# A change to a kernel

A Trainium2 kernel in raw Bass. Each change is traced through the code before it is run; then its result is given, and at the end why.

## The inputs

From the reference program:

~~~python
D_MODEL = 1024
BATCH = 1
SEQ = 512
DEPTH = 1
DEC_BATCH = 1
DEC_SEQ = 64
PAST_LEN = 512
CHUNK = 64
N_META = 16
QBLOCK = 128
EPS = 1e-6
D_SSM = 2 * D_MODEL
SSM_HEAD_DIM = 64
SSM_HEADS = D_SSM // SSM_HEAD_DIM
SSM_GROUPS = 8
SSM_HPG = SSM_HEADS // SSM_GROUPS
D_STATE = 128
CONV_W = 4
D_CONV = D_SSM + 2 * SSM_GROUPS * D_STATE
ATTN_HEADS = 16
ATTN_HEAD_DIM = 64
D_ATTN = ATTN_HEADS * ATTN_HEAD_DIM
D_FF = 2816
OFF_XBC = D_SSM
OFF_DT = OFF_XBC + D_CONV
OFF_Q = OFF_DT + SSM_HEADS
OFF_K = OFF_Q + D_ATTN
OFF_V = OFF_K + D_ATTN
OFF_F = OFF_V + D_ATTN
OFF_GS = OFF_F + ATTN_HEADS
OFF_GA = OFF_GS + D_MODEL
D_IN_PROJ = OFF_GA + D_MODEL
kernel_name = 'fox_ssd_gated_hybrid_stream'
~~~

The reference program's inputs, by name, type and shape:

~~~text
x_prompt: float32 [1, 512, 1024]
x_sample: float32 [1, 64, 1024]
cache_k: float32 [1, 1, 512, 16, 64]
cache_v: float32 [1, 1, 512, 16, 64]
cache_logf: float32 [1, 1, 512, 16]
state_ssm: float32 [1, 1, 32, 64, 128]
state_conv: float32 [1, 1, 3, 4096]
meta_tokens: float32 [16, 1024]
norm_ffn1: float32 [1, 1024]
ffn1_w_in: float32 [1, 1024, 5632]
ffn1_w_out: float32 [1, 2816, 1024]
norm_mix: float32 [1, 1024]
w_in: float32 [1, 1024, 11312]
conv_w: float32 [1, 4, 4096]
conv_b: float32 [1, 4096]
dt_bias: float32 [1, 32]
a_log: float32 [1, 32]
d_skip: float32 [1, 32]
f_bias: float32 [1, 16]
ssm_norm: float32 [1, 2048]
w_br_ssm: float32 [1, 2048, 1024]
w_br_attn: float32 [1, 1024, 1024]
w_out: float32 [1, 1024, 1024]
norm_ffn2: float32 [1, 1024]
ffn2_w_in: float32 [1, 1024, 5632]
ffn2_w_out: float32 [1, 2816, 1024]
norm_final: float32 [1024]
~~~

## The kernel

This version passes the check below. Parts that the changes do not touch are left out, as marked.

~~~python
from contextlib import ExitStack, contextmanager
import concourse.bass as bass
from concourse import mybir
F32 = mybir.dt.float32
F32R = mybir.dt.float32r
BF16 = mybir.dt.bfloat16
ALU = mybir.AluOpType
ACT = mybir.ActivationFunctionType
AX = mybir.AxisListType
P = 128
D = 1024
SAMPLE = 64
META = 16
SEQ = 512
PROMPT = META + SEQ
TOK = SAMPLE + PROMPT
PAST = 512
KT = D // P
FF = 2816
HEADS = 16
# ... lines 21 to 31 left out
OFF_F = OFF_V + D
OFF_GS = OFF_F + HEADS
OFF_GA = OFF_GS + D
# ... lines 35 to 37 left out
TILES = 5
# ... lines 39 to 41 left out
PC_CONVW, PC_CONVB, PC_NORM, PC_SSMN, PC_STATE, PC_END = 0, 128, 160, 192, 208, 304
# ... lines 43 to 49 left out
class Count:
    def __init__(self, start=0):
        self.n, self.i, self.per = start, None, 0
    def __call__(self, more=0):
        v = self.n + more
        return v if self.i is None or self.per == 0 else self.i * self.per + v
    def up(self, k=1):
        self.n += k
        return self()
@contextmanager
def looped(eng, iters, counts, pers):
    base = [c.n for c in counts]
    with eng.Fori(0, iters) as i:
        for c, p in zip(counts, pers):
            c.i, c.per = i, p
        yield i
        moved = [c.n - b for c, b in zip(counts, base)]
        assert moved == list(pers), (moved, list(pers))
    for c, b, p in zip(counts, base, pers):
        c.i, c.per, c.n = None, 0, b + p * iters
class Stream:
    def __init__(self):
        self.duo = Count()
        self.uses = [Count(), Count()]
        self.out = Count(KT)
        self.act = Count(KT)
        self.dve = Count()
    def all(self):
# ... lines 78 to 86 stand in the diff
STAGES = JOBS + 2
def pieces(duos, ahead=0):
    return [("lin", n, t, ahead, ()) for n in duos for t in range(OUTS[MID[n]])]
def flat(steps):
    for step in steps:
        if step[0] == "lin":
            yield from (inner for _, inner in step[4])
        yield step
QUARTERS = {1: [(0, 0), (0, 2), (0, 3), (0, 5)], 2: [(0, 3), (0, 6), (1, 1), (1, 3)], TILES: [(0, 2), (1, 2), (2, 2), (3, 2)]}
def with_splits(steps):
    out = []
    for step in steps:
        if step[0] == "lin":
            n, t = step[1:3]
            quarters = tuple((3 * k + 2, ("split", n, c, t)) for c, (at, k) in enumerate(QUARTERS[OUTS[MID[n]]]) if at == t)
            step = step[:4] + (tuple(sorted(quarters + step[4], key=lambda inner: inner[0])), )
        out.append(step)
    return out
def first_pieces(ahead, within=lambda n, t: ()):
    order = []
    for piece in pieces([0, 1, 2], ahead):
# ... lines 108 to 114 left out
def ssd_window(duos, g):
    before = {
        0: [("prep", g), ("convA", g, 3, 0), ("convB", g, 2, 0), ("cst", g), ("convB", g, 3, 0)],
        6: [("rows", 1, 0)] * (g == 0),
        7: [("convA", 1, 0, 0), ("convA", 1, 1, 0)] * (g == 0),
        8: [("convB", 1, 0, 0), ("convA", 1, 2, 0), ("convB", 1, 1, 0)] * (g == 0) + [("fetch",)] * (g == 1),
    }
# ... lines 122 to 130 left out
    order = []
    for at, piece in enumerate(pieces(duos)):
        order += before.get(at, []) + [piece[:4] + (tuple((3 * k + 2, inner) for k, inner in within.get(at, ())),)]
    return with_splits(order)
def heads_window():
    half = 0
    taken = {}
    for (n, t), more in zip([(0, 2), (0, 3), (0, 4), (1, 0), (1, 1), (2, 0), (2, 1)], (4, 6, 6, 8, 8, 8, 4)):
        room = 3 * KT // (1 if (n, t) != (2, 1) else 2)
        taken[n, t] = tuple(((m // 2 * 2 + 2) * room // more - (1 if m % 2 else 2), ("half", half + m)) for m in range(more))
        half += more
    assert half == 2 * STAGES
    taken[0, 0] = ((11, ("enter",)), )
    taken[2, 1] += ((20, ("leave",)), )
# ... lines 145 to 156 stand in the diff
    return i * MID_OUTS + (KT + 1 + OUT_AT[n] + t + 1)
def conv_in(i, g, j):
    return freed(i, 3 * g + 1 + j // 2, j % 2)
def conv_tile(i, g, j):
    return i * 4 + (2 * g + j) if j < 2 else i * 2 + (2 * KT + (j - 2) * GROUPS + g)
def score_span(t):
    before = PAST if t == 0 else t * P - SAMPLE
    return before, before + ROWS[t]
def key_blocks(t):
    return TILES if t == 0 else t + 1
def fox_ssd_hybrid_kernel(nc, x_prompt, x_sample, cache_k, cache_v, cache_logf, state_ssm, state_conv,
# ... lines 168 to 173 left out
    with ctx:
        def sb(name, shape, dt=F32, scope=ctx):
            return scope.enter_context(nc.sbuf_tensor(name, shape, dt))
        def sem(name):
            return ctx.enter_context(nc.semaphore(name))
        h_spill = nc.dram_tensor("h_spill", [P, KT * TOK], F32).ap()
        oa_spill = nc.dram_tensor("oa_spill", [KT, P, TOK], F32).ap()
        os_spill = nc.dram_tensor("os_spill", [2 * KT, P, TOK], F32).ap()
# ... lines 182 to 187 left out
        xah = sb("xah", [P, KT, TOK], F32R)
        xal = sb("xal", [P, KT, TOK], F32R)
# ... lines 190 to 197 left out
        tokt = sb("tokt", [P, TILES, P])
        scanm = sb("scanm", [48, TOK])
        ps = ctx.enter_context(nc.psum_tensor("ps", [P, 8 * BANK], F32))
        passed = sem("passed")
        def bank(b, n, rows=P, at=0):
            return ps[0:rows, b * BANK + at:b * BANK + at + n]
        def halves(b, rows=P):
# ... lines 205 to 219 stand in the diff
            tcol = sb("tcol", [48, 8], F32, s)
            tx = sb("tx", [48, TOK], F32, s)
            tb = sb("tb", [48, TOK], F32, s)
            tsteps = sb("tsteps", [48, TOK], F32, s)
            tsum = sb("tsum", [48, TOK], F32, s)
            tdec = sb("tdec", [32, TOK], F32, s)
            tstack = sb("tstack", [P, TOK], F32, s)
# ... lines 227 to 231 left out
            lft = sb("lft", [P, TILES, 64], F32, s)
            one16 = sb("one16", [16, PAST], F32, s)
        with ExitStack() as s:
            qz = sb("qz", [P, 4, TOK], F32, s)
            kT = sb("kT", [P, 2, TOK], F32, s)
            vt = sb("vt", [P, TILES, 256], F32, s)
# ... lines 238 to 250 left out
            with ExitStack() as g:
# ... lines 252 to 260 left out
                yg = sb("yg", [P, TILES, 256], F32, g)
# ... lines 262 to 266 left out
                yT = sb("yT", [P, 2, TOK], F32, g)
                cst = yT[0:3, :, 0:512]
            with ExitStack() as g:
                bias = sb("bias", [P, 2, PAST + P + PROMPT], F32, g)
                p0 = sb("p0", [P, PAST + P], F32, g)
                pp = sb("pp", [P, 2, TOK], F32, g)
                pt = sb("pt", [P, 2, TILES * P], F32, g)
                kcr = pt[:, :, :].rearrange("p a b -> p (a b)")[:, 0:PAST * 2].rearrange("p (a c) -> p a c", a=4)
                otok = sb("otok", [P, TILES, 256], F32, g)
                ktok = sb("ktok", [P, TILES, 256], F32, g)
                oT = pp
                mx = sb("mx", [P, 4], F32, g)
# ... lines 279 to 286 stand in the diff
        par_in, consts, par_T, par_ready = sem("par_in"), sem("consts"), sem("par_T"), sem("par_ready")
        raw_ready = [sem("raw_ready0"), sem("raw_ready1")]
        hi_ready, split_done = sem("hi_ready"), sem("split_done")
        lin_out, act_free, dve_free = sem("lin_out"), sem("act_free"), sem("dve_free")
        gated, full_ready, xhi_ready, x_ready = sem("gated"), sem("full_ready"), sem("xhi_ready"), sem("x_ready")
# ... lines 292 to 296 left out
        heads_left, ssd_left = sem("heads_left"), sem("ssd_left")
# ... lines 298 to 314 left out
        stage_in = [sem("stage_in0"), sem("stage_in1")]
# ... lines 316 to 318 left out
        win1, wout1, winp = rows_of(ffn1_w_in), rows_of(ffn1_w_out), rows_of(w_in)
        win2, wout2 = rows_of(ffn2_w_in), rows_of(ffn2_w_out)
        wbs, wba, wo = rows_of(w_br_ssm), rows_of(w_br_attn), rows_of(w_out)
# ... lines 322 to 327 left out
        X_MIX = KT + FF // P + KT
        SPLITS_MIX = FF // P + 3 * 4 + 2
        block = ctx.enter_context(nc.Block())
        @block.sync
        def _(sp):
            st = Stream()
            def load(slot, parts):
                sp.wait_ge(split_done, st.duo(PRIMED - 1))
                for dst, src in parts:
                    sp.dma_start(dst, src).then_inc(raw_ready[slot], 16)
                st.duo.up()
                st.uses[slot].up()
            def r(slot, k0, k1, c0, c1):
                return raw[:, slot, k0:k1, c0:c1]
            def wide(s, w, c):
                load(s, [(r(s, 0, 4, 0, 256), w[:, 0:4, bass.ds(c, 256)]),
                         (r(s, 4, KT, 0, 256), w[:, 4:KT, bass.ds(c, 256)])])
# ... lines 345 to 347 left out
            def ffn(win, wout, slots):
                for t0, nt in THIRDS:
                    with looped(sp, nt // 2, st.all(), [2, 1, 1, 0, 0, 0]) as i:
                        for n, s in enumerate(slots):
                            pair(s, win, i * 256 + (t0 + n) * P, FF)
                    with looped(sp, 2, st.all(), [2, 1, 1, 0, 0, 0]) as i:
                        for n, s in enumerate(slots):
                            c, m = i * 512 + n * 256, nt // 2
                            load(s, [(r(s, 0, m, 0, 256), wout[:, t0:t0 + m, bass.ds(c, 256)]),
                                     (r(s, m, nt, 0, 256), wout[:, t0 + m:t0 + nt, bass.ds(c, 256)])])
            ffn(win1, wout1, (0, 1))
# ... lines 359 to 366 stand in the diff
                elif kind == "x":
                    wide(s, winp, i * 512 + (OFF_XBC + g * 256))
                elif kind == "bc":
                    pair(s, winp, i * 256 + (OFF_XBC + D_SSM + g * P), GROUPS * NSTATE)
                elif kind in ("q0", "q1"):
                    c = bass.ds(i * 256 + (OFF_Q + P * (kind == "q1")), P)
# ... lines 373 to 380 stand in the diff
                b, hd = hh % 2, i * 4 + hh
                for q in range(2):
                    sp.dma_start(bias[64 * q:64 * q + 64, b, 0:PAST + P],
                                 bias0_rows[bass.ds(hd, 1), q, :].to_broadcast([64, PAST + P])).then_inc(bias_in[b], 16)
                sp.dma_start(bias[:, b, PAST + P:], biasp_rows[bass.ds(hd, 1), :].to_broadcast([P, PROMPT]))\
                    .then_inc(bias_in[b], 16)
            def store_rows(to_sample, to_prompt, c, src, s):
                to_s = to_sample[0, 0].rearrange("t h d -> t (h d)")[:, bass.ds(c, 256)]
                to_p = to_prompt[0, 0].rearrange("t h d -> t (h d)")[:, bass.ds(c, 256)]
                sp.dma_start(to_s, src[0:64, 0, :]).then_inc(s, 16)
                sp.dma_start(to_p[0:64], src[64:128, 0, :]).then_inc(s, 16)
                sp.dma_start(to_p[64:448].rearrange("(t p) c -> p t c", p=P), src[:, 1:4, :]).then_inc(s, 16)
                sp.dma_start(to_p[448:528], src[0:80, 4, :]).then_inc(s, 16)
            def mid(now, steps):
# ... lines 395 to 402 stand in the diff
                        i = now + step[2]
                        sp.wait_ge(seg_ready, i * 10 + (PRIMED + 5 * g))
                        sp.wait_ge(dec_ready, i * 2 + (PRIMED + g))
                        sp.wait_ge(sraw_T, i * 2 + (PRIMED + g))
                        sp.dma_start(brow[:, :, :], acs_rows[bass.ds(i * 8 + 4 * g, 4), :].partition_broadcast(P))\
                            .then_inc(brow_in, 16)
                        sp.dma_start(sraw[:, :, :], state_rows(state_ssm, i * 2 + g)).then_inc(sraw_in, 16)
                    elif kind == "cst":
                        sp.wait_ge(cst_ready, i * 2 + (PRIMED + g + 1))
                        for k, dst in enumerate((conv_sample[0, 0], conv_prompt[0, 0])):
                            for c0, n, off in ((0, 256, i * 512 + 256 * g), (256, P, i * 256 + (D_SSM + P * g)),
                                               (384, P, i * 256 + (D_SSM + D + P * g))):
                                sp.dma_start(dst[:, bass.ds(off, n)], cst[:, k, c0:c0 + n]).then_inc(cst_out, 16)
                    elif kind == "s4":
                        sp.wait_ge(yT_ready, i * 4 + (PRIMED + 2 * g + 2))
                        sp.dma_start(os_spill[bass.ds(i * 4 + 2 * g, 2)].rearrange("j p t -> p j t"), yT[:, :, :])\
                            .then_inc(yT_out, 16)
                        sp.wait_ge(sto_ready, i * 2 + (PRIMED + g + 1))
                        for k, dst in enumerate((ssm_sample, ssm_prompt)):
# ... lines 422 to 431 left out
                    elif kind == "cache":
                        sp.wait_ge(act_free, i * MID_OUTS + (KT + 1 + OUT_AT[7]))
# ... lines 434 to 436 left out
                    elif kind == "half" and g in (10, 20):
# ... lines 438 to 440 left out
                    elif kind == "leave":
                        sp.wait_ge(oT_ready, i * 2 + (PRIMED + 2))
                        sp.dma_start(oa_spill[bass.ds(i * 2, 2)].rearrange("j p t -> p j t"), oT[:, :, :]).then_inc(oT_out, 16)
# ... lines 444 to 446 left out
                        sp.sem_inc(heads_left, 1)
            for n in range(3):
                load_mid(0, n)
            sp.wait_ge(heads_left, 1)
            mid(0, FIRST_STEPS)
# ... lines 452 to 462 stand in the diff
                sp.wait_ge(fin_ready, f)
                sp.dma_start(y_prompt[0, 48:432, c].rearrange("(t p) c -> p t c", p=P), ytok[:, 1:4, c]).then_inc(y_out, 16)
                sp.dma_start(y_sample[0, :, c], ytok[0:64, 0, c]).then_inc(y_out, 16)
                sp.dma_start(y_prompt[0, 0:48, c], ytok[80:128, 0, c]).then_inc(y_out, 16)
                sp.dma_start(y_prompt[0, 432:512, c], ytok[0:80, 4, c]).then_inc(y_out, 16)
            sp.wait_ge(y_out, 128)
        @block.gpsimd
        def _(pool):
            chain = Count()
# ... lines 472 to 474 left out
            def settle():
                pool.sem_inc(passed, 1)
            pool.sem_inc(z_used, PRIMED)
            for half in range(2):
                c = slice(512 * half, 512 * half + 512)
                if half:
                    pool.wait_ge(lin_out, 4)
                for dst, src in ((xin[0:64, 0, :], x_sample[0, :, c]), (xin[64:80, 0, :], meta_tokens[:, c]),
# ... lines 483 to 485 left out
                    pool.dma_start(dst, src).then_inc(x_in[half], 16)
# ... lines 487 to 506 left out
            pool.dma_start(h_spill, F1["h"][:, :, :].rearrange("p k t -> p (k t)")).then_inc(h_out, 16)
            pool.wait_ge(h_out, 16)
            pool.wait_ge(x_ready, X_MIX)
            for dst, src in ((clf[:, :, :], cache_logf[0, 0].rearrange("(a p) h -> p a h", p=P)),
# ... lines 511 to 513 left out
                pool.dma_start(dst, src).then_inc(t_in, 16)
# ... lines 515 to 533 left out
            pool.sem_inc(heads_left, 1)
            nsplit, hparts = Count(SPLITS_MIX), Count()
            def split_quarter(slot, c, cols):
                if c < 3:
                    pool.wait_ge(hi_part, hparts.up())
                else:
                    pool.wait_ge(hi_ready, nsplit.up())
# ... lines 541 to 543 left out
                if c == 3:
                    ins.then_inc(split_done, 1)
            def mid(now, steps):
                for step in flat(steps):
# ... lines 548 to 550 left out
                    if kind == "lin" and MID[g] == "z":
# ... lines 552 to 555 left out
                        pool.wait_ge(act_free, freed(i, step[1], t))
# ... lines 557 to 559 left out
                    elif kind == "lin" and MID[g] == "x" and step[2] == 0:
# ... lines 561 to 563 left out
                        settle()
# ... lines 565 to 569 left out
                    elif kind == "s1":
# ... lines 571 to 576 left out
                        for dst, src in ((xd, tokt[0:m, t, bass.ds(hs + 32, 4)]), (xdd, tokt[0:m, t, bass.ds(hs + 64, 4)]),
                                         (xsk, dsk[0:m, bass.ds(hs, 4)])):
                            last = pool.tensor_tensor(dst[0:m, b, :].rearrange("p (h c) -> p h c", h=4), xv,
                                                      src.unsqueeze(2).to_broadcast([m, 4, HD]), ALU.mult)
                        last.then_inc(xd_ready, 1)
                    elif kind == "fetch":
# ... lines 583 to 595 stand in the diff
                        settle()
                        pool.dma_start(G2["full"][:, b, :], src[bass.ds(i * 2 + (t0 + b), 1)].rearrange("o p t -> p (o t)"))\
                            .then_inc(stage_in[b], 16)
                n += KT
            pool.wait_ge(x_ready, n + KT)
            pool.dma_start(G2["h"][:, :, :].rearrange("p k t -> p (k t)"), h_spill).then_inc(h_back, 16)
        @block.scalar
        def _(act):
            st = Stream()
            chain, full, sq, rinvs, summed = Count(), Count(), Count(), Count(), Count()
            xhi = Count()
# ... lines 607 to 611 left out
            def split(slot, free_at, cols=256):
                act.wait_ge(raw_ready[slot], split_uses(slot))
                act.wait_ge(lin_out, free_at)
                act.activation(wh[:, slot, :, 0:cols], raw[:, slot, :, 0:cols], ACT.Copy).then_inc(hi_ready, 1)
            def split_quarter(slot, c, free_at, cols):
                if c == 0:
                    act.wait_ge(raw_ready[slot], split_uses(slot))
                    act.wait_ge(lin_out, free_at)
                k = slice(2 * c, 2 * c + 2)
                act.activation(wh[:, slot, k, 0:cols], raw[:, slot, k, 0:cols], ACT.Copy).then_inc(hi_ready if c == 3 else hi_part, 1)
# ... lines 622 to 625 left out
            def norm(dst):
# ... lines 627 to 633 left out
                act.activation(G["rs"][:, :], G["rs"][:, :], ACT.Sqrt).then_inc(rs_ready, 1)
                if dst is None:
                    return
                with looped(act, KT // 2, [full], [2]) as i:
                    for b in range(2):
                        act.wait_ge(full_ready, full(1))
                        act.activation(dst[:, bass.ds(i * 2 + b, 1), :], G["full"][:, b:b + 1, :], ACT.Copy).then_inc(xhi_ready, 1)
                        full.up()
            def ffn(slots, last=False):
                for t0, nt in THIRDS:
                    with looped(act, nt // 2, st.all() + [full], [2, 1, 1, 4, 0, 0, 2]) as i:
                        for n, s in enumerate(slots):
                            split(1 - s, st.out())
                            st.duo.up()
                            act.wait_ge(lin_out, st.out.up(2))
                            act.wait_ge(full_ready, full())
                            act.activation(in_halves(G["act"][:, :]), halves(4 * n), ACT.Silu).then_inc(gated, 1)
                            act.wait_ge(full_ready, full(1))
                            act.activation(G["xbh"][:, bass.ds(i * 2 + n, 1), :], G["full"][:, n:n + 1, :], ACT.Copy)\
                                .then_inc(xhi_ready, 1)
# ... lines 654 to 664 left out
            G = F1
            for dst, src in (
# ... lines 667 to 675 left out
                act.dma_start(dst, src).then_inc(par_in, 16)
# ... lines 677 to 679 left out
            act.activation(wh[:, 0], raw[:, 0], ACT.Copy).then_inc(hi_ready, 1)
            act.wait_ge(par_T, 1)
            act.activation(par[:, :], bank(7, PC_END), ACT.Copy).then_inc(par_ready, 1)
            act.wait_ge(par_ready, 1)
            act.mul(parh[:, :], par[:, 0:PC_NORM], 0.5).then_inc(par_ready, 1)
            for f in range(KT):
                act.wait_ge(lin_out, f + 1)
                act.activation(G["h"][:, f, :], bank(2 * (f % 3), TOK), ACT.Copy).then_inc(act_free, 1)
            act.wait_ge(act_free, KT)
# ... lines 689 to 697 left out
            act.wait_ge(lin_out, st.out.up())
            act.activation(in_halves(tx[:, :]), halves(0, 48), ACT.Copy).then_inc(act_free, 1)
# ... lines 700 to 713 left out
            act.activation(lft[0:80, 4, 0:48], lt[0:80, 4, 0:48], ACT.Copy).then_inc(t_act, 1)
            def stage(i, n):
                k = n - 1
                if 0 <= k < JOBS:
# ... lines 718 to 722 left out
                    act.activation(pt[:, k % 2, :].rearrange("p (b q) -> p b q", b=TILES)[:, 0:nb, 0:m],
                                   bank(6, TILES * P).rearrange("p (b q) -> p b q", b=TILES)[:, 0:nb, 0:m],
                                   ACT.Copy).then_inc(pt_ready, 1)
# ... lines 726 to 733 left out
            def mid(now, steps):
                for step in flat(steps):
# ... lines 736 to 740 left out
                    elif kind == "lin":
# ... lines 742 to 744 left out
                        act.wait_ge(lin_out, st.out.up())
                        if k == "z":
                            zb = (g + t) % 2
                            if steps is FIRST_STEPS and t == 0:
                                act.wait_ge(heads_left, 1)
                            act.wait_ge(z_used, i * 10 + (PRIMED + 5 * g + t - 1))
                            act.activation(zt[0:m, zb, :], bank(b, 256, m), ACT.Tanh, scale=0.5)
                            act.activation(zr[0:m, zb, :], bank(b, 256, m), ACT.Copy).then_inc(act_free, 1)
                        elif k in ("x", "bc"):
                            j = t + (2 if k == "bc" else 0)
# ... lines 755 to 757 left out
                            act.activation(xp[:, j, CS_:CS_ + SAMPLE], bank(b, SAMPLE), ACT.Copy)
                            act.activation(xp[:, j, CP_:CP_ + HALF - SAMPLE], bank(b, HALF - SAMPLE, at=SAMPLE), ACT.Copy)
                            act.activation(xp[:, j, CP_ + HALF - SAMPLE:CW], bank(b + 1, HALF), ACT.Copy).then_inc(act_free, 1)
                        elif k == "v":
                            act.activation(vt[0:m, t, :], bank(b, 256, m), ACT.Copy).then_inc(act_free, 1)
                        elif k in ("q0", "q1"):
# ... lines 764 to 769 stand in the diff
                        if t == OUTS[k] - 1:
                            st.duo.up()
                    elif kind == "prep":
                        act.wait_ge(sraw_T, i * 2 + (PRIMED + g + 1))
                        act.wait_ge(yo_ready, i * 10 + (PRIMED + 5 * g))
                        act.wait_ge(s_ready, i * 10 + (PRIMED + 5 * g))
                        act.activation(sini[:, :], bank(6, 256), ACT.Copy).then_inc(sini_ready, 1)
# ... lines 777 to 779 left out
                        act.activation(dec[:, :, 4], brow[:, :, TOK - 1], ACT.Exp).then_inc(dec_ready, 1)
                    elif kind == "convA":
                        i, j = now + step[3], step[2]
                        act.wait_ge(hist_ready, i * 2 + (g + 1))
                        act.wait_ge(act_free, conv_in(i, g, j))
                        act.wait_ge(cv_done, i * 8 + (PRIMED + 4 * g + j - 1))
                        col = conv_tile(i, g, j)
                        act.activation(cvt[:, j % 2, :], xp[:, j, 0:CO], ACT.Identity, scale=parh[:, bass.ds(col, 1)],
                                       bias=parh[:, bass.ds(col + PC_CONVB, 1)]).then_inc(tap0_ready, 1)
                    elif kind == "convB":
# ... lines 790 to 792 left out
                        act.activation(th[:, :], cvt[:, j % 2, :], ACT.Tanh).then_inc(tanh_ready, 1)
                    elif kind == "cst":
                        act.wait_ge(cst_T, i * 2 + (PRIMED + g + 1))
                        if g == 0:
                            act.wait_ge(heads_left, i + 1)
                        else:
                            act.wait_ge(yT_out, i * 32 + 16)
                        act.activation(cst[:, :, :], bank(6, 1024, 3).rearrange("p (k c) -> p k c", k=2), ACT.Copy).then_inc(cst_ready, 1)
                    elif kind == "s1":
# ... lines 802 to 805 left out
                        act.activation(xbt[0:m, b, :], bank(4, 384, m), ACT.Copy).then_inc(xb_ready, 1)
# ... lines 807 to 814 left out
                    elif kind == "s3":
# ... lines 816 to 818 left out
                        for j, b in enumerate((6, 4)):
# ... lines 820 to 822 left out
                            act.activation(yT[:, j, :], bank(b, TOK), ACT.Copy,
                                           scale=par[:, bass.ds(i * 4 + (PC_SSMN + 2 * g + j), 1)]).then_inc(yT_ready, 1)
                    elif kind == "s4":
# ... lines 826 to 828 left out
                        act.activation(sto[:, :, :].rearrange("p a b -> p (a b)"), bank(6, 512), ACT.Copy).then_inc(sto_ready, 1)
                    elif kind == "enter":
                        act.wait_ge(ssd_left, i + 1)
                        for n in range(3):
                            act.wait_ge(ktok_T, i * 3 + (n + 1))
                            m, t1 = ROWS[2 * n], min(2 * n + 2, TILES)
                            act.activation(ktok[0:m, 2 * n:t1, :].rearrange("p t c -> p (t c)"), bank(4 + n, 256 * (t1 - 2 * n), m),
                                           ACT.Copy).then_inc(ktok_ready, 1)
                    elif kind == "cache":
                        for p in range(2):
                            act.wait_ge(kc_T, i * 2 + (p + 1))
                            act.activation(kcT[:, p, :], bank(7 - 3 * p, PAST), ACT.Copy).then_inc(kc_ready, 1)
                    elif kind == "leave":
# ... lines 842 to 871 stand in the diff
                loads = part < 2
                with looped(act, 2, st.all() + stage, [2, 1, 1, 4, 0, 4] + [2 * loads, 2 * loads]) as i:
                    for n, s in enumerate((1, 0)):
                        split(1 - s, st.out())
                        st.duo.up()
                        for u in range(2):
# ... lines 878 to 880 left out
                            if loads:
                                x_upper(dst, m, u)
                            elif dst is not None:
                                act.wait_ge(dve_free, PRIMED + 3 * KT + st.dve())
                                act.activation(dst[:, bass.ds(m, 1), :], G["h"][:, bass.ds(m, 1), :], ACT.Copy).then_inc(xhi_ready, 1)
            act.wait_ge(dve_free, PRIMED + 7 * KT)
            act.wait_ge(x_ready, X_MIX + 4 * KT)
            norm(xah)
# ... lines 889 to 891 left out
            for f in range(KT):
# ... lines 893 to 895 left out
                act.activation(ytok[0:80, 4, f * P:(f + 1) * P], pv[0:80, 4, :], ACT.Copy).then_inc(fin_ready, 1)
        @block.vector
        def _(dve):
            st = Stream()
            chain, full, xhi, summed, nsplit = Count(), Count(), Count(), Count(PRIMED), Count()
# ... lines 901 to 905 left out
            def split(slot, cols=256):
                dve.wait_ge(hi_ready, nsplit.up())
                dve.tensor_tensor(wl[:, slot, :, 0:cols], raw[:, slot, :, 0:cols], wh[:, slot, :, 0:cols].bitcast(F32), ALU.subtract)\
                    .then_inc(split_done, 1)
            def x_lower(dst, k, src, hi):
                dve.wait_ge(xhi_ready, xhi.up())
                dve.tensor_tensor(dst[:, bass.ds(k, 1), :], src, hi[:, bass.ds(k, 1), :].bitcast(F32), ALU.subtract)\
                    .then_inc(x_ready, 1)
            def norm(which, split_it=True):
                dve.wait_ge(sq_summed, summed.up(KT))
                link(dve.tensor_scalar(in_halves(G["rs"][:, :]), halves(0), 1.0 / D, EPS, ALU.mult, ALU.add))
                dve.reciprocal(G["rs"][:, :], G["rs"][:, :]).then_inc(rinv_ready, 1)
                dve.wait_ge(rs_ready, roots.up())
                def scaled(i, k):
                    dve.scalar_tensor_tensor(out=G["full"][:, k % 2, :], in0=G["h"][:, bass.ds(i * 2 + k, 1), :].rearrange("p o t -> p (o t)"),
                                             scalar=par[:, bass.ds(i * 2 + (PC_NORM + KT * which + k), 1)],
                                             in1=G["rs"][:, :], op0=ALU.mult, op1=ALU.mult).then_inc(full_ready, 1)
# ... lines 923 to 931 left out
                with looped(dve, KT // 2 - 1, [full, xhi], [2, 2]) as i:
                    for b in range(2):
                        x_lower(xal, i * 2 + b, G["full"][:, b:b + 1, :], xah)
                        dve.wait_ge(x_ready, xhi())
# ... lines 936 to 938 left out
            def add_to_h(m, b, again):
                dve.wait_ge(lin_out, st.out.up())
# ... lines 941 to 946 left out
            def ffn(slots, last=False):
                for t0, nt in THIRDS:
                    with looped(dve, nt // 2, st.all() + [full, xhi, nsplit, hid], [2, 1, 1, 4, 0, 0, 2, 2, 2, 2]) as i:
                        for n, s in enumerate(slots):
# ... lines 951 to 955 left out
                            dve.tensor_tensor(in_halves(G["full"][:, n, :]), in_halves(G["act"][:, :]), halves(4 * n + 2), ALU.mult)\
                                .then_inc(full_ready, 1)
                            full.up()
                            dve.wait_ge(full_ready, full())
# ... lines 960 to 976 left out
            G = F1
# ... lines 978 to 985 left out
            dve.wait_ge(act_free, KT + 1)
# ... lines 987 to 1015 left out
            def stage(i, n):
# ... lines 1017 to 1036 left out
            def mid(now, steps):
                for step in flat(steps):
# ... lines 1039 to 1063 left out
                    elif kind == "s1":
# ... lines 1065 to 1068 left out
                        if tau == 0:
                            dve.wait_ge(heads_left, i + 1)
# ... lines 1071 to 1082 left out
                    elif kind == "s2":
# ... lines 1084 to 1086 left out
                        if t == 0:
# ... lines 1088 to 1094 left out
                            dve.tensor_copy(spr[:, 0, :], bank(7, 256, at=256)).then_inc(s_ready, 1)
# ... lines 1096 to 1108 left out
                        dve.tensor_tensor(y2[0:m, :], bank(6, 256, m, at=256), xsk[0:m, tau % 2, :], ALU.add).then_inc(y_used, 1)
# ... lines 1110 to 1116 left out
                    elif kind == "s3":
# ... lines 1118 to 1123 left out
                            ins = dve.reciprocal(a, a)
                        ins.then_inc(rv_ready, 1)
                        dve.wait_ge(rt_ready, i * 2 + (g + 1))
                        for t in range(TILES):
                            a = yg[0:ROWS[t], t, :]
                            ins = dve.tensor_scalar(a, a, ssq[0:ROWS[t], t:t + 1], None, ALU.mult)
# ... lines 1130 to 1147 stand in the diff
                    dve.wait_ge(h_back, 16)
                with looped(dve, 2, [nsplit, xhi, st.out, st.dve, chain], [2, 4 * (part < 3), 4, 4, 4 * (part in (1, 2))]) as i:
                    for n, s in enumerate((1, 0)):
                        split(1 - s)
                        for u in range(2):
                            m, b = i * 4 + (2 * n + u), 2 * (2 * n + u)
                            if part == 3:
                                add_to_h(m, b, False)
                                continue
                            dve.wait_ge(lin_out, st.out.up())
                            hm = in_halves(G["h"][:, bass.ds(m, 1), :].rearrange("p o t -> p (o t)"))
                            gt = in_halves(gates[:, bass.ds(m + 8 * (part > 0), 1), :].rearrange("p o t -> p (o t)"))
                            to = hm if part == 0 else in_halves(G["act"][:, :])
                            if part:
                                dve.wait_ge(dve_free, st.dve(PRIMED))
                            ins = dve.scalar_tensor_tensor(out=to, in0=gt, scalar=1.0, in1=halves(b), op0=ALU.add, op1=ALU.mult)
                            if part:
# ... lines 1165 to 1170 left out
                            src = G["h"][:, bass.ds(m, 1), :] if part == 2 else G["full"][:, u:u + 1, :]
# ... lines 1172 to 1178 left out
        def _(pe):
            st = Stream()
            nsq, xr, full, hid = Count(), Count(), Count(), Count()
            for s in (sq_summed, cst_T, sraw_T, st_ready, yo_ready, yd_ready, yT_T, sf_T, fin_T):
                pe.sem_inc(s, PRIMED)
            def duo_split():
                pe.wait_ge(split_done, st.duo(PRIMED + 1))
                st.duo.up()
            def unit(slot, j, xh, xl, nk, b, before_last=None, between=lambda at: None, tiles_after=None):
                for k in range(nk):
                    if tiles_after is not None:
                        pe.wait_ge(x_ready, tiles_after + k + 1)
                    if before_last is not None and k == nk - 1:
                        before_last()
                    for w, x in ((wh, xh), (wh, xl), (wl, xh)):
                        for a in range(2):
                            ins = pe.matmul(bank(b + a, HALF), w[:, slot, k, j * P:(j + 1) * P], x[:, k, a * HALF:(a + 1) * HALF],
                                            start=(k == 0 and w is wh and x is xh), stop=(k == nk - 1 and w is wl))
                        if k == nk - 1 and w is wl:
                            ins.then_inc(lin_out, 1)
                        between(3 * k + (w is wl) + (x is xl or w is wl))
                st.out.up()
            def token_tile(slot, t, b, between):
                m = ROWS[t]
                for k in range(KT):
                    for w, x in ((wh, xah), (wh, xal), (wl, xah)):
                        ins = pe.matmul(bank(b, 256, m), x[:, k, t * P:t * P + m], w[:, slot, k, :],
                                        start=(k == 0 and w is wh and x is xah), stop=(k == KT - 1 and w is wl))
                        if k == KT - 1 and w is wl:
                            ins.then_inc(lin_out, 1)
# ... lines 1209 to 1224 left out
            def ffn(slots, last=False):
                for t0, nt in THIRDS:
                    with looped(pe, nt // 2, st.all() + [full, hid], [2, 0, 0, 4, 0, 0, 2, 2]) as i:
                        for n, s in enumerate(slots):
# ... lines 1229 to 1233 left out
                            pe.wait_ge(full_ready, full(-1))
# ... lines 1235 to 1249 left out
            G = F1
# ... lines 1251 to 1254 left out
            turn(bank(7, 96, at=208), prow[0:96, 2, :]).then_inc(par_T, 1)
            for f in range(KT):
                if f % 4 == 0:
                    pe.wait_ge(x_in[f // 4], 16 * 5)
                if f >= 3:
                    pe.wait_ge(act_free, f - 2)
                for t in range(TILES):
                    ins = turn(bank(2 * (f % 3), ROWS[t], at=t * P), xin[0:ROWS[t], t, (f % 4) * P:(f % 4 + 1) * P])
                ins.then_inc(lin_out, 1)
# ... lines 1264 to 1313 left out
            def turn_probs(i, k):
# ... lines 1315 to 1322 left out
                for b in range(key_blocks(t)):
                    kw = P if b < 4 or t == 0 else ROWS[4]
                    src = p0[:, b * P:b * P + P] if t == 0 else pp[0:m, t % 2, b * P:b * P + kw]
# ... lines 1326 to 1337 left out
            def mid(i, steps):
                for step in steps:
# ... lines 1340 to 1342 left out
                    elif kind == "lin":
# ... lines 1344 to 1349 left out
                        if n == 0 and t == 0:
                            pe.wait_ge(act_free, st.act(-1 if step[3] else 0))
                            pe.wait_ge(t_act, 4)
                        else:
                            pe.wait_ge(act_free, st.act(-1))
# ... lines 1355 to 1359 left out
                    elif kind == "prep":
# ... lines 1361 to 1364 left out
                        turn(bank(6, P, at=P), sraw[:, 1, :]).then_inc(sraw_T, 1)
                    elif kind == "cst":
                        pe.wait_ge(act_free, conv_in(i, g, 3))
# ... lines 1368 to 1424 left out
                    elif kind == "enter":
                        pe.wait_ge(act_free, i * MID_OUTS + (KT + 1 + MID_OUTS))
                        pe.wait_ge(sto_ready, i * 2 + (PRIMED + 2))
                        pe.wait_ge(yT_ready, i * 4 + (PRIMED + 4))
                        for n in range(3):
                            for t in range(2 * n, min(2 * n + 2, TILES)):
                                for p in range(2):
                                    ins = turn(bank(4 + n, P, ROWS[t], at=t % 2 * 256 + p * P), kT[:, p, t * P:t * P + ROWS[t]])
                            ins.then_inc(ktok_T, 1)
                    elif kind == "cache":
                        pe.wait_ge(kc_in, i * 16 + 16)
                        pe.wait_ge(ktok_ready, i * 3 + 1)
                        for p in range(2):
                            for a in range(4):
                                ins = turn(bank(7 - 3 * p, P, at=a * P), kcr[:, a, p * P:(p + 1) * P])
                            ins.then_inc(kc_T, 1)
                    elif kind == "leave":
                        pe.wait_ge(o_ready, i * JOBS + JOBS)
                        for p in range(2):
                            for t in range(TILES):
                                ins = turn(bank(4 + 2 * p, ROWS[t], at=t * P), otok[0:ROWS[t], t, p * P:(p + 1) * P])
                            ins.then_inc(o_T, 1)
            mid(0, FIRST_STEPS)
            with looped(pe, 3, st.all(), [10, 0, 0, MID_OUTS, MID_OUTS, 0]) as i:
                mid(i, LOOP_STEPS)
            mid(3, LAST_STEPS)
# ... lines 1451 to 1464 stand in the diff
                pe.wait_ge(x_ready, xr())
                with looped(pe, 2, st.all(), [2, 0, 0, 4, 0, 4]) as i:
                    for n, s in enumerate((1, 0)):
                        duo_split()
                        for u in range(2):
                            pe.wait_ge(dve_free, st.dve(PRIMED - 1))
                            unit(s, u, xh, xl, KT, 2 * (2 * n + u))
                            st.dve.up()
            norm()
            full.up(KT)
# ... lines 1475 to 1477 left out
            for f in range(KT):
                pe.wait_ge(full_ready, full.up())
                if f >= 4:
                    pe.wait_ge(fin_ready, f - 3)
                for t in range(TILES):
# ... lines 1483 to 1490 left out
def kernel(**inputs):
# ... lines 1492 to 1497 left out
    for name in _INS:
        a = _np.ascontiguousarray(inputs[name])
        arrays[f"in_{name}_dram"] = a
        args.append(nc.dram_tensor(f"in_{name}_dram", a.shape, _mybir.dt.from_np(a.dtype), kind="ExternalInput").ap())
    for i, shape in enumerate(_OUTS):
        args.append(nc.dram_tensor(f"out_{i}_dram", shape, _mybir.dt.float32, kind="ExternalOutput").ap())
# ... lines 1504 to 1506 left out
~~~

## The check

Each version is built for the chip and then run in the instruction-level simulator with its race detector on. The run must end, and the outputs must be finite and agree with the reference within bounds. A version can fail by a data race, a semaphore race, a deadlock, NaN or inf, wrong values, a read of memory that it has not written, or a refusal by the build. The simulator fills memory that was never written with NaN and refuses most reads of bytes that still belong to an earlier tile.

## Change 1, to the kernel above

~~~diff
--- before.py
+++ after.py
@@ -78,9 +78,13 @@
         return [self.duo, *self.uses, self.out, self.act, self.dve]
 PRIMED = 2
 MID = ["z", "x", "bc", "z", "x", "bc", "v", "q0", "q1", "k"]
-MID_SLOT = [1, 0] * 5
-OUTS = {"z": TILES, "v": TILES, "x": 2, "bc": 2, "q0": 1, "q1": 1, "k": 2}
-MID_OUTS = sum(OUTS[k] for k in MID)
+DUOS = len(MID)
+GATE_DUOS = 8
+MID += ["gate"] * GATE_DUOS
+MID_SLOT = [1, 0] * (len(MID) // 2)
+OUTS = {"z": TILES, "v": TILES, "x": 2, "bc": 2, "q0": 1, "q1": 1, "k": 2, "gate": 2}
+MID_OUTS = sum(OUTS[k] for k in MID[:DUOS])
+GATE_OUTS = 2 * GATE_DUOS
 OUT_AT = [sum(OUTS[k] for k in MID[:n]) for n in range(len(MID))]
 MID_PER = [10, 5, 5, MID_OUTS, MID_OUTS, 0]
 JOBS = 4 * TILES
@@ -145,12 +149,34 @@
     order = first_pieces(1, lambda n, t: taken.get((n, t), ()))
     at = [step[1:3] for step in order].index((0, 2))
     return [("rows", 0, 1)] + order[:at] + [("cache",)] + order[at:]
+def gates_window():
+    order, half = [], 0
+    for at, piece in enumerate(pieces(range(DUOS, DUOS + GATE_DUOS))):
+        inner = []
+        if at == 0:
+            inner = [(11, ("enter",))]
+        elif half < 2 * STAGES:
+            inner = [((m // 2 + 1) * 3 * KT // 2 - (1 if m % 2 else 2), ("half", half + m)) for m in range(4)]
+            half += 4
+        elif at == 2 * GATE_DUOS - 4:
+            inner = [(6, ("leave",))]
+        elif at == 2 * GATE_DUOS - 3:
+            inner = [(11, ("stage", 1))]
+        elif at == 2 * GATE_DUOS - 1:
+            inner = [(5 + 2 * k, ("oa", k)) for k in range(KT)]
+        if at == 1:
+            order.append(("cache",))
+        if at == 6:
+            order.append(("stage", 0))
+        order.append(piece[:4] + (tuple(inner),))
+    assert half == 2 * STAGES
+    return with_splits(order)
 FIRST_STEPS = [("rows", 0, 0)] + first_pieces(0)
 SSD_STEPS = ssd_window([3, 4, 5], 0) + ssd_window([6, 7, 8, 9], 1)
 LOOP_STEPS = SSD_STEPS + heads_window()
-LAST_STEPS = SSD_STEPS + [("enter",), ("cache",)] + [("half", h) for h in range(2 * STAGES)] + [("leave",)]
+LAST_STEPS = SSD_STEPS + gates_window()
 def split_cols(n):
-    return P if MID[(n + 1) % len(MID)] in ("q0", "q1") else 256
+    return P if n + 1 < DUOS and MID[n + 1] in ("q0", "q1") else 256
 def lin_bank(n, t):
     return 3 if n == t == 0 else 2 * ((OUT_AT[n] + t) % 2)
 def freed(i, n, t):
@@ -205,15 +231,12 @@
             return ps[0:rows, b * BANK:(b + 2) * BANK].rearrange("p (a n) -> p a n", a=2)[:, :, 0:HALF]
         def in_halves(ap):
             return ap.rearrange("p (a n) -> p a n", a=2)
-        def ffn_buffers(scope, tag):
-            return {"h": sb("h" + tag, [P, KT, TOK], F32, scope),
-                    "xbh": sb("xbh" + tag, [P, KT, TOK], F32R, scope),
-                    "xbl": sb("xbl" + tag, [P, KT, TOK], F32R, scope),
-                    "act": sb("act" + tag, [P, TOK], F32, scope),
-                    "full": sb("full" + tag, [P, 2, TOK], F32, scope),
-                    "rs": sb("rs" + tag, [P, TOK], F32, scope)}
+        FFN_BUFFERS = {"h": ([P, KT, TOK], F32), "xbh": ([P, KT, TOK], F32R), "xbl": ([P, KT, TOK], F32R),
+                       "act": ([P, TOK], F32), "full": ([P, 2, TOK], F32), "rs": ([P, TOK], F32)}
+        def ffn_buffers(scope, tag, names):
+            return {n: sb(n + tag, *FFN_BUFFERS[n], scope) for n in names}
         with ExitStack() as s:
-            F1 = ffn_buffers(s, "1")
+            F1 = ffn_buffers(s, "1", ("h", "xbh", "xbl", "act", "full", "rs"))
             xin = sb("xin", [P, TILES, 512], F32, s)
             prow = sb("prow", [P, 3, P], F32, s)
         with ExitStack() as s:
@@ -279,8 +302,9 @@
                 rsum = sb("rsum", [P, 4], F32, g)
                 rinv = sb("rinv", [P, 4], F32, g)
         with ExitStack() as s:
-            G2 = ffn_buffers(s, "2")
+            G2 = ffn_buffers(s, "2", ("xbh", "full", "act", "rs"))
             gates = sb("gates", [P, 2 * KT, TOK], F32, s)
+            G2.update(ffn_buffers(s, "2", ("h", "xbl")))
             ytok = gates[:, 0:9, :].rearrange("p a b -> p (a b)")[:, 0:TILES * D].rearrange(
                 "p (t c) -> p t c", t=TILES)
         x_in = [sem("x_in0"), sem("x_in1")]
@@ -359,8 +383,8 @@
             load(0, [(r(0, 0, KT, 0, SSM_HEADS), winp[:, :, OFF_DT:OFF_DT + SSM_HEADS]),
                      (r(0, 0, KT, SSM_HEADS, 48), winp[:, :, OFF_F:OFF_F + HEADS])])
             def load_mid(i, n):
-                if n >= len(MID):
-                    i, n = i + 1, n - len(MID)
+                if n >= DUOS:
+                    i, n = i + 1, n - DUOS
                 kind, s, g = MID[n], MID_SLOT[n], n // 3
                 if kind == "z":
                     wide(s, winp, i * 512 + g * 256)
@@ -373,8 +397,11 @@
                     load(s, [(r(s, 0, 4, 0, P), winp[:, 0:4, c]), (r(s, 4, KT, 0, P), winp[:, 4:KT, c])])
                 else:
                     wide(s, winp, i * 256 + {"k": OFF_K, "v": OFF_V}[kind])
-            def load_gate(n):
-                wide((1, 0)[n % 2], winp, OFF_GA + n * 256)
+            def load_late(n):
+                if n < GATE_DUOS:
+                    wide((1, 0)[n % 2], winp, (OFF_GA, OFF_GS)[n // 4] + n % 4 * 256)
+                else:
+                    wide((1, 0)[n % 2], wba, (n - GATE_DUOS) * 256)
             def cached(cache, c):
                 return cache[0, 0].rearrange("(a p) h d -> p a (h d)", p=P)[:, :, bass.ds(c, 256)]
             def load_bias(i, hh):
@@ -395,8 +422,8 @@
                 for step in flat(steps):
                     i, kind, g = now, step[0], step[1] if len(step) > 1 else 0
                     if kind == "split" and step[2] == 3:
-                        if steps is LAST_STEPS and g + 3 >= len(MID):
-                            load_gate(g + 3 - len(MID))
+                        if steps is LAST_STEPS and g + 3 >= DUOS:
+                            load_late(g + 3 - DUOS)
                         else:
                             load_mid(now + (steps is LOOP_STEPS and g < 3), g + 3)
                     elif kind == "rows":
@@ -452,11 +479,11 @@
             with looped(sp, 3, st.all(), MID_PER[:3] + [0, 0, 0]) as i:
                 mid(i, LOOP_STEPS)
             mid(3, LAST_STEPS)
-            load_gate(3)
-            for w, off in ((winp, OFF_GS), (wba, 0), (wbs[:, 0:KT], 0), (wbs[:, KT:2 * KT], 0), (wo, 0)):
+            load_late(GATE_DUOS + 3)
+            for w in (wbs[:, 0:KT], wbs[:, KT:2 * KT], wo):
                 with looped(sp, 2, st.all(), [2, 1, 1, 0, 0, 0]) as i:
                     for n, s in enumerate((1, 0)):
-                        wide(s, w, i * 512 + (off + n * 256))
+                        wide(s, w, i * 512 + n * 256)
             ffn(win2, wout2, (1, 0))
             for f in (KT // 2, KT):
                 c = slice((f - KT // 2) * P, f * P)
@@ -583,13 +610,17 @@
                         pool.wait_ge(ssd_left, i + 1)
                         settle()
                         pool.memset(pp[:, :, 0:SAMPLE], 0.0).then_inc(pz_ready, 1)
+                    elif kind == "stage":
+                        pool.wait_ge(heads_left, 4 + g)
+                        settle()
+                        k0, k1 = ((0, 5), (5, KT))[g]
+                        pool.dma_start(G2["h"][:, k0:k1, :], oa_spill[k0:k1].rearrange("j p t -> p j t")).then_inc(stage_in[g], 16)
             mid(0, FIRST_STEPS)
             with looped(pool, 3, [chain, nsplit, hparts], [2 * TILES, 10, 30]) as i:
                 mid(i, LOOP_STEPS)
             mid(3, LAST_STEPS)
-            pool.wait_ge(heads_left, 5)
-            n = X_MIX
-            for src, t0 in ((oa_spill, 0), (os_spill, 0), (os_spill, KT)):
+            n = X_MIX + KT
+            for src, t0 in ((os_spill, 0), (os_spill, KT)):
                 with looped(pool, 4, [], []) as i:
                     for b in range(2):
                         pool.wait_ge(x_ready, i * 2 + (n + b - 1))
@@ -764,6 +795,9 @@
                             p = int(k == "q1")
                             act.activation(in_halves(qz[0:HD, 2 * p, :]), halves(b)[0:HD], ACT.Copy)
                             act.activation(in_halves(qz[HD:P, 2 * p + 1, :]), halves(b)[HD:P], ACT.Copy).then_inc(act_free, 1)
+                        elif k == "gate":
+                            act.activation(in_halves(gates[:, 2 * (n - DUOS) + t, :]), halves(b), ACT.Tanh, scale=0.5)\
+                                .then_inc(act_free, 1)
                         else:
                             act.activation(in_halves(kT[:, t, :]), halves(b), ACT.Copy).then_inc(act_free, 1)
                         st.act.up()
@@ -842,30 +876,22 @@
                         for p in range(2):
                             act.wait_ge(o_T, i * 2 + (p + 1))
                             act.activation(oT[:, p, :], bank(4 + 2 * p, TOK), ACT.Copy).then_inc(oT_ready, 1)
+                    elif kind == "oa":
+                        if g == 0:
+                            act.wait_ge(stage_in[0], 16)
+                            act.wait_ge(stage_in[1], 16)
+                        act.activation(G2["xbh"][:, g, :], G2["h"][:, g, :], ACT.Copy).then_inc(xhi_ready, 1)
             mid(0, FIRST_STEPS)
             with looped(act, 3, st.all() + [chain], MID_PER + [0]) as i:
                 mid(i, LOOP_STEPS)
             mid(3, LAST_STEPS)
             G = G2
-            stage = [Count(), Count()]
+            stage = [Count(1), Count(1)]
             def x_upper(dst, k, b):
                 u = stage[b]
                 u.up()
                 act.wait_ge(stage_in[b], u.n * 16 if u.i is None else u.i * (16 * u.per) + u.n * 16)
                 act.activation(dst[:, bass.ds(k, 1), :], G["full"][:, b:b + 1, :], ACT.Copy).then_inc(xhi_ready, 1)
-            act.wait_ge(heads_left, 5)
-            for part in range(2):
-                with looped(act, 2, st.all() + stage, [2, 1, 1, 4, 4, 0, 1, 1]) as i:
-                    for n, s in enumerate((1, 0)):
-                        split(1 - s, st.out())
-                        st.duo.up()
-                        for u in range(2):
-                            act.wait_ge(lin_out, st.out.up())
-                            act.activation(in_halves(gates[:, bass.ds(i * 4 + (8 * part + 2 * n + u), 1), :]
-                                                     .rearrange("p o t -> p (o t)")),
-                                           halves(2 * (2 * n + u)), ACT.Tanh, scale=0.5).then_inc(act_free, 1)
-                            st.act.up()
-                        x_upper(G["xbh"], i * 2 + (4 * part + n), n)
             for part, dst in enumerate((xah, G["xbh"], xah, None)):
                 if dst is not None:
                     act.wait_ge(lin_out, st.out())
@@ -1130,18 +1156,14 @@
                         ins.then_inc(yn_ready, 1)
                     elif kind == "enter":
                         dve.wait_ge(ssd_left, i + 1)
+                    elif kind == "oa":
+                        x_lower(G2["xbl"], g, G2["h"][:, g:g + 1, :], G2["xbh"])
             mid(0, FIRST_STEPS)
             with looped(dve, 3, [chain, nsplit], [48, 10]) as i:
                 mid(i, LOOP_STEPS)
             mid(3, LAST_STEPS)
-            st.out.up(4 * MID_OUTS)
+            st.out.up(4 * MID_OUTS + GATE_OUTS)
             G = G2
-            for part in range(2):
-                with looped(dve, 2, [nsplit, xhi, st.out], [2, 2, 4]) as i:
-                    for n, s in enumerate((1, 0)):
-                        split(1 - s)
-                        st.out.up(2)
-                        x_lower(G["xbl"], i * 2 + (4 * part + n), G["full"][:, n:n + 1, :], G["xbh"])
             dve.wait_ge(act_free, KT + 1 + 4 * MID_OUTS + 2 * KT)
             for part, (hi, lo) in enumerate(((xah, xal), (G["xbh"], G["xbl"]), (xah, xal), (None, None))):
                 if part == 3:
@@ -1451,14 +1473,6 @@
             G = G2
             pe.wait_ge(oT_ready, PRIMED + 8)
             pe.wait_ge(s_free, PRIMED + 4 * JOBS)
-            for part in range(2):
-                with looped(pe, 2, st.all(), [2, 0, 0, 4, 4, 0]) as i:
-                    for n, s in enumerate((1, 0)):
-                        duo_split()
-                        for u in range(2):
-                            pe.wait_ge(act_free, st.act(-1))
-                            unit(s, u, xah, xal, KT, 2 * (2 * n + u))
-                            st.act.up()
             pe.wait_ge(act_free, st.act())
             for xh, xl in ((G["xbh"], G["xbl"]), (xah, xal), (G["xbh"], G["xbl"]), (xah, xal)):
                 xr.up(KT)
~~~

### Trace

1. The diff in order.
- Tables: `MID` grows by 8 `gate` duos (10 to 17), with `MID_SLOT`, `OUTS`, `MID_OUTS`, `GATE_OUTS`.
- `gates_window()` runs the last heads stages inside the gate duos; `split_cols` changes.
- `ffn_buffers` takes names; G2 order becomes xbh, full, act, rs, gates, h, xbl.
- SP: `load_late` replaces `load_gate`.
- Pool: `stage` DMAs `oa_spill` into `G2["h"]`; the old oa pass goes.
- Act: a `gate` evacuation and `oa` copies; the gate loops and a `heads_left` wait go; `stage` counts start at 1.
- DVE: `oa` lowers; the loops with `split(1 - s)` go.
- PE: the gate loops go.

2. Tables. `MID_OUTS` = 5+2+2+5+2+2+5+1+1+2 = 27, as before. `OUT_AT[10]` = 27, so `lin_bank(10,0)` = 2 and the preceding `(9,1)` has index 26, bank 0. Gate pieces alternate banks 2-3 and 0-1. PE waits `st.act(-1)`, so the bank pair's previous tile is evacuated. This closes.

3. Window positions. `2 * STAGES` = 44 halves, four per piece at 1 to 11. Positions are 10, 11, 22, 23, inside `between`'s range 0 to 23. Piece 12 takes `leave` at 6, piece 13 `stage 1` at 11, piece 15 takes `oa` 0..7 at 5, 7, ..., 19. The assert holds. `QUARTERS[2]` gives splits of each gate duo at 11 and 20 on t=0, and 5 and 11 on t=1.

4. Loads. SP at split n, c=3 calls `load_late(n-7)`: n=7 gives 0, n=17 gives 10, and then `load_late(11)`. Gate 0 has slot 1, matching `MID_SLOT[10]`. Offsets: 0..3 from OFF_GA, 4..7 from OFF_GS, 8..11 from wba columns 0..768. Act writes `gates` index `2*(n-DUOS)+t`, GA in 0..7 and GS in 8..15, as the removed `8 * part` did. `split_cols(17)` = 256. This closes.

5. Memory overlap. TOK is 592. xbh takes 18944 bytes, full 4736, act and rs 2368 each, so gates runs from 28416 to 66304, h to 85248. Do gates overwrite live buffers? qz, kT, vt end at 9472+4736+5120 = 19328; the s-scope lines 238 to 250 are left out, so the start of `bias` cannot be formed. Act runs `enter` (waiting `ssd_left` 4) before evacuating (10,0), which covers SSD buffers. The live heads buffers cannot be placed from the printed lines, so this remains undecided.

6. `h` loads. Pool `stage 0` waits `heads_left` 4: one from pool and three leaves, so spills 0..5 exist and k 0..4 are read. `stage 1` waits 5, all leaves. Act `oa 0` waits both `stage_in` at 16. DVE `x_lower` waits `xhi_ready`, which follows the Act copy that waited for the DMA. Read order closes.

7. `stage_in` counts. After `Count(1)`, the first `x_upper` raises n to 2 and waits 32, the second use waits 48, and the next trip adds 16·2. Each slot got 16 from `stage` and then 16 per full load. The pool's first full load waits `X_MIX + 7`; the end is `X_MIX + 3*KT`, plus KT for `h_back`, as before. Closes.

8. Output counts. DVE's removed loops advanced `st.out` by 2·2·2·2 = 16, equal to `GATE_OUTS`. It waits `act_free` for KT+1+108+16. PE's remaining `st.act()` wait covers all gate tiles and `oT_ready` covers banks 4 to 7. Closes.

9. Removed ordering around `split_done`. Two engines increment it. Pool's `split_quarter` has `if c == 3: ins.then_inc(split_done, 1)`; DVE's `split` has `.then_inc(split_done, 1)`. Before the change the handover was pool for gate duo 0, DVE for gate duo 1. Between them stood the heads stages, `leave`, and Act's `wait_ge(heads_left, 5)`. Does an order survive now?

10. The new handover. Number duos with wba0 = 18, wba1 = 19. Pool makes wl of duo 18 at split 17: c2 and c3 both in piece (17,1), c3 at position 11. Pool's signals to others, such as `pz_ready` at `fetch` and `stage 1` at piece 13, precede that split. After it, pool's next signal is a full load's `stage_in`.

11. What does DVE's split of duo 19 wait on? First `act_free` for all gate tiles: Act evacuating (17,1). Then `hi_ready` from Act's `split(1 - s, st.out())`. Act waits `raw_ready` of duo 19 and `lin_out` of (17,1). PE's (17,1) needs only duo 17 split. SP's load of duo 19 waits `split_done` at `st.duo(PRIMED - 1)` = 20, which with the priming of 2 means 18 splits, duos 0 to 17. None of these needs pool's c3 of duo 18.

12. Could the `x_upper` wait supply it? In the first trip Act runs `split(1 - s, ...)` before any `x_upper`, and DVE runs `split(1 - s)` before its lowers. The DVE `oa` steps wait on `xhi_ready` from Act only. So the pool increment that should bring the count to 21 (2 + 19 splits) and the DVE increment meant for 22 are unordered.

13. Effect. PE's `duo_split` for duo 18 is `wait_ge(split_done, st.duo(PRIMED + 1))` = 21. Pool's or DVE's increment can meet it. If DVE's came first, PE would read `wl[:, 1]` while pool's last quarter is still being written. The Trainium skill (architecture overview) says engines run in parallel and synchronise only through semaphores, so likely timing (the pool quarter is short, while Act has further `oa` copies) gives no order. DVE's handling of `split` inside `mid` (lines 1039 to 1063) is left out; a wait on `split_done` there would close this, but the printed lines show only `nsplit` moving there, 10 per trip.

14. Remaining places. SP `cache` waits `act_free` at KT+1+OUT_AT[7], long met. PE `enter` waits 3·27+36 = 117 = 9+108, reached before (10,0) is evacuated. SP `leave` follows PE `leave` in the same piece. No cycle appears.

15. Weighing. Counts, columns, banks and stage loads hold. Step 5 stays undecided. The fault met on the printed lines is step 13: the wait for duo 18 can be satisfied by either of two unordered increments. It is an ordering fault independent of values, so the forecast is a semaphore race, with moderate doubt from the omitted DVE lines.

Verdict before the run: it fails with a semaphore race (chance of passing: 36 in 100).

### Result

The version failed with a semaphore race.

~~~text
SemaphoreRace: DVE (I-6943) increments semaphore 110:split_done from 86 to 87 and is not ordered after SP (I-800)'s wait for it >= 86, which can be met by Pool (I-2051) (incremented it to 86) and also by this update: on hardware the wait may pass after either.
~~~

## Trying a fix

Step 13 found it. Pool's increment of `split_done` to 86 is its last split, wba duo 0; DVE's to 87 is its `split` of wba duo 1. SP waits for 86 to load wba duo 2, the same count PE awaits. DVE lacks a wait for 86.

~~~diff
--- before.py
+++ after.py
@@ -1166,4 +1166,5 @@
             G = G2
             dve.wait_ge(act_free, KT + 1 + 4 * MID_OUTS + 2 * KT)
+            dve.wait_ge(split_done, PRIMED + SPLITS_MIX + 4 * DUOS + GATE_DUOS)
             for part, (hi, lo) in enumerate(((xah, xal), (G["xbh"], G["xbl"]), (xah, xal), (None, None))):
                 if part == 3:
~~~

The new wait is for 2 + 36 + 40 + 8 = 86, so DVE's increment to 87 follows every increment that SP's and PE's waits count. Pool's last split needs nothing that DVE does later, so no deadlock should arise. The remaining risk is a hidden fault: where `gates` and the early `h` load lie against the live heads buffers rests on lines left out. Chance of passing: 82 in 100.

The patched version passed the check.

The pass confirms the wait for 86 and shows no deadlock. The patch cures the fault: DVE's next increment now follows Pool's last one, which SP's and PE's waits count. It gives up only the chance for DVE's first late split to overlap Pool's last; the change stays whole. The simulator's check also found no fault in the layout that the forecast doubted, but the patched version was not run on a chip.

## Why change 1 failed

The rule behind the message: an increment that a `>=` wait did not count, but that could meet it in place of a counted one, must be ordered after that wait, or after the increments that it counted.

In the passing kernel, SP passed the wait on Pool's last split before its `heads_left` increment at `leave`. Act's `act.wait_ge(heads_left, 5)` then stood before its first late split, and so before DVE's. The change removed that wait and moved `leave` ahead of Pool's last split.

On a chip a late Pool could let SP refill `raw` before the split ends: harm is possible, not run.

The trace in hindsight. The forecast was right. Step 12 decided it, on steps 10 and 11: nothing printed puts Pool's last split before DVE's first. The 21 and 22 of steps 12 and 13 are counts local to one numbering of the duos; the run's values are 86 and 87. Step 13 names PE's `duo_split` wait; the message names SP's wait for the same value. Step 9 listed the removed `heads_left` wait but did not trace its link through SP. The doubt in step 13 about left-out DVE lines is settled by the message. Step 5 stayed undecided for lack of lines; the patched version keeps that layout and passed, which settles nothing about a chip.

To carry over. When work moves so that one semaphore's increments pass from one engine to another at a new place, check that the second engine's first increment is ordered after every wait that the first engine's last increment is meant to meet, or after the increments that such a wait counts, and follow any removed wait back through the engines that carried that order.
